# A change to a kernel

A Trainium2 kernel in raw Bass. Each change is traced through the code before it is run; then its result is given, and at the end why.

## The inputs

From the reference program:

~~~python
D_MODEL = 1024
BATCH = 1
SEQ = 512
DEPTH = 1
DEC_BATCH = 8
DEC_SEQ = 1
PAST_LEN = 512
PAGE_SIZE = 128
SSD_HEADS = 16
SSD_HEAD_DIM = 64
SSD_WIDTH = SSD_HEADS * SSD_HEAD_DIM
SSD_GROUPS = 2
SSD_STATE = 128
SSD_CONV = 4
SSD_CONV_DIM = SSD_WIDTH + 2 * SSD_GROUPS * SSD_STATE
SSD_CHUNK = 128
SC_WIDTH = 512
SC_CONV = 3
SB_HEADS = 8
SB_HEAD_DIM = 64
SB_WIDTH = SB_HEADS * SB_HEAD_DIM
SB_BLOCK = 128
SB_BIAS_INIT = -6.0
N_BRANCHES = 3
D_FF = 2816
EPS = 1e-6
IN_SPLITS = (N_BRANCHES * D_MODEL, SSD_WIDTH, SSD_CONV_DIM, SSD_HEADS,
             SC_WIDTH, SC_WIDTH, SC_WIDTH, SB_WIDTH, SB_WIDTH, SB_WIDTH)
IN_COLS = sum(IN_SPLITS)
kernel_name = "hybrid_ssd_shortconv_stickbreaking_macaron_step"
~~~

The reference program's inputs, by name, type and shape:

~~~text
x_prompt: float32 [1, 512, 1024]
x_sample: float32 [8, 1, 1024]
cache_sb_k: float32 [1, 40, 128, 8, 64]
cache_sb_v: float32 [1, 40, 128, 8, 64]
page_table: int32 [8, 4]
state_ssd: float32 [1, 8, 16, 64, 128]
state_ssd_conv: float32 [1, 8, 3, 1536]
state_sc_conv: float32 [1, 8, 2, 512]
ffn1_norm: float32 [1, 1024]
ffn1_w_gate: float32 [1, 1024, 2816]
ffn1_w_up: float32 [1, 1024, 2816]
ffn1_w_down: float32 [1, 2816, 1024]
mix_norm: float32 [1, 1024]
w_in: float32 [1, 1024, 8720]
gate_bias: float32 [1, 3072]
ssd_conv_w: float32 [1, 4, 1536]
ssd_conv_b: float32 [1, 1536]
ssd_dt_bias: float32 [1, 16]
ssd_a_log: float32 [1, 16]
ssd_d: float32 [1, 16]
ssd_norm: float32 [1, 1024]
sc_conv_w: float32 [1, 3, 512]
sb_q_norm: float32 [1, 64]
sb_k_norm: float32 [1, 64]
sb_logit_bias: float32 [1, 8]
w_proj_a: float32 [1, 1024, 1024]
w_proj_b: float32 [1, 512, 1024]
w_proj_c: float32 [1, 512, 1024]
w_out: float32 [1, 1024, 1024]
ffn2_norm: float32 [1, 1024]
ffn2_w_gate: float32 [1, 1024, 2816]
ffn2_w_up: float32 [1, 1024, 2816]
ffn2_w_down: float32 [1, 2816, 1024]
~~~

## The kernel

This version passes the check below. Parts that the changes do not touch are left out, as marked.

~~~python
from contextlib import ExitStack
import concourse.bass as bass
from concourse import mybir
F32 = mybir.dt.float32
F32R = mybir.dt.float32r
I32 = mybir.dt.int32
ALU = mybir.AluOpType
ACT = mybir.ActivationFunctionType
AX_X = mybir.AxisListType.X
ds = bass.ds
P = 128
D = 1024
NP = 512
NS = 8
T = NP + NS
HALF = T // 2
DT = D // P
D_FF = 2816
FT = D_FF // P
EPS = 1e-6
HD = 64
SB_HEADS = 8
SB_T = SB_HEADS * HD // P
PAGES = 4
SSD_HEADS = 16
SSD_T = SSD_HEADS * HD // P
GROUPS = 2
GT = SSD_T // GROUPS
CH = NP // P
XBC_T = SSD_T + 2 * GROUPS
SC_T = 4
COL_GATE = 0
COL_Z = 3 * D
COL_XBC = COL_Z + D
COL_DT = COL_XBC + XBC_T * P
COL_SCB = COL_DT + SSD_HEADS
COL_SCC = COL_SCB + SC_T * P
COL_SCX = COL_SCC + SC_T * P
COL_Q = COL_SCX + SC_T * P
COL_K = COL_Q + SB_T * P
COL_V = COL_K + SB_T * P
KMAX = 8
STAGES = 4
SPLITS = 2
DOWN_K = [(0, 8), (8, 7), (15, 7)]
GATES = 3 * DT
G_PRE, G_K, G_V, G_POST = 4, NS, NS, 2
G_PREP = GATES - G_PRE - G_K - G_V - G_POST
G0_PREP = G_PRE + G_K
G0_V = G0_PREP + G_PREP
GATE_SLOTS = 4
SLOTS = 4
U_FFN1A, O_FFN1A = 0, 0
U_FFN1B, O_FFN1B = 2 * FT, 2 * FT
U_DT, O_DT = U_FFN1B + 3 * DT, O_FFN1B + DT
U_ATT, O_ATT = U_DT + 1, O_DT + 1
U_GATE, O_GATE = U_ATT + 8 * SB_T, O_ATT + 8 * SB_T
U_SSD, O_SSD = U_GATE + GATES - G_POST, O_GATE + GATES - G_POST
U_POST, O_POST = U_SSD + 3 * SC_T, O_SSD + 3 * SC_T
U_MERGE, O_MERGE = U_POST + G_POST, O_POST + G_POST
U_MERGE_A, O_MERGE_A = U_MERGE + DT, O_MERGE + 2 * DT
U_OUT, O_OUT = U_MERGE_A + DT, O_MERGE_A + DT
U_FFN2A, O_FFN2A = U_OUT + DT, O_OUT + DT
U_FFN2B, O_FFN2B = U_FFN2A + 2 * FT, O_FFN2A + 2 * FT
U_END = U_FFN2B + 3 * DT
SCORE_AT = [0, 512, 1024, 896]
SCORE_W = [512, 384, 256, 128]
SCORES = 1280
SCORE_PARTS = (slice(640, SCORES), slice(0, 640))
CONSTS = 6
class Signal:
    def __init__(self, sem, n):
        self.sem, self.n = sem, n
    def now(self, i, k=0):
        return self.n * i + (self.n + k + 1)
    def before(self, i, k=0):
        return self.n * i + (k + 1)
class Chain:
    def __init__(self, eng, sem):
        self.eng, self.sem, self.n, self.step = eng, sem, 0, 0
    def __call__(self, ins):
        ins.then_inc(self.sem, 1)
        self.n += 1
        self.eng.wait_ge(self.sem, self.n + self.step)
    def loop(self, i, per):
        self.step, self.first, self.per = per * i, self.n, per
    def end(self, turns):
        assert self.n == self.first + self.per, (self.n - self.first, self.per)
        self.step, self.n = 0, self.first + self.per * turns
def build(nc, ins, outs):
    ctx = ExitStack()
    with ctx:
        def sb(name, shape, dt=F32):
            return ctx.enter_context(nc.sbuf_tensor(name, shape, dt))
        def sem(name):
            return ctx.enter_context(nc.semaphore(name))
        ARENA = 128 * 1024
# ... lines 98 to 112 left out
        after = sb("after", [P, P])
# ... lines 114 to 125 left out
        ps = ctx.enter_context(nc.psum_tensor("ps", [P, 8, 512], F32))
        flat = ps[:, :, :].rearrange("p b c -> p (b c)")
        def plan(at, *tenants):
            made = []
            for name, shape, dt in tenants:
                size = 4
                for n in shape[1:]:
                    size *= n
                made.append(nc.alloc_sbuf_tensor_at(name, shape, dt, offset=arena_at + at))
                at += (size + 31) // 32 * 32
            assert at <= ARENA, (tenants[0][0], at, ARENA)
            return made + [at]
# ... lines 138 to 182 left out
        def x_tile(t):
            return xb[:, t, 0:NP]
        x_kept = nc.dram_tensor("x_kept", (P, DT, T), F32, kind="Internal").ap()
        bc_kept = nc.dram_tensor("bc_kept", (2 * GROUPS * NS, P), F32, kind="Internal").ap()
        q_kept = nc.dram_tensor("q_kept", (SB_T * NS, P), F32, kind="Internal").ap()
        gates_kept = nc.dram_tensor("gates_kept", (P, GATES, T), F32, kind="Internal").ap()
        row_e, row_s, row_l = sq[0:SSD_HEADS, :], sumsq[0:SSD_HEADS, :], cs_t[:, :]
        def acc(o):
            return ps[:, 2 * (o % 2):2 * (o % 2) + 2, 0:HALF]
        def halves(ap):
            return ap.rearrange("p (a b) -> p a b", a=2)
# ... lines 194 to 220 left out
        def signal(name, n):
            signals.append(Signal(sem(name), n))
            return signals[-1]
# ... lines 224 to 319 left out
        def kpm(w):
            return w.rearrange("l (k p) m -> (l p) k m", p=P)
        w = {n: kpm(ins[n]) for n in ("ffn1_w_gate", "ffn1_w_up", "ffn1_w_down", "w_in", "w_proj_a", "w_proj_bc", "w_out",
                                      "ffn2_w_gate", "ffn2_w_up", "ffn2_w_down")}
        def load_unit(u0, step, src, kt):
            s = u0 % STAGES
            nc.sync.wait_ge(unit_split, u0 + 1 + step)
            nc.sync.dma_start(stage[:, s, 0:kt, :], src).then_inc(w_landed[s], 16)
        def round_unit(u0, step, kt):
            s, r = u0 % STAGES, u0 % SPLITS
            nc.scalar.wait_ge(w_landed[s], 16 * (u0 // STAGES + 1) + 16 // STAGES * step)
            nc.scalar.wait_ge(unit_done, u0 + 1 + step)
            nc.scalar.activation(w_hi[:, r, 0:kt, :], stage[:, s, 0:kt, :], ACT.Copy).then_inc(hi_ready, 1)
        def rest_unit(u0, step, kt):
            s, r = u0 % STAGES, u0 % SPLITS
            nc.vector.wait_ge(hi_ready, u0 + 1 + step)
            nc.vector.tensor_tensor(w_lo[:, r, 0:kt, :], stage[:, s, 0:kt, :], w_hi[:, r, 0:kt, :].bitcast(F32),
                                    ALU.subtract).then_inc(unit_split, 1)
# ... lines 338 to 356 left out
        def evac_buffer(g):
            return (silu, prod)[g % 2]
        def take_gate(u0, o0, g, step=0):
            nc.vector.wait_ge(gate_kept[g % 2], 16 * (g // 2 + 1) + 8 * step)
            wait_unit(nc.vector, u0, step)
            nc.vector.tensor_tensor(halves(evac_buffer(g)[:, :]), acc(o0), halves(rstd[:, :]), ALU.mult
                                    ).then_inc(acc_read, 1)
        def keep_gate(o0, g, step=0):
            wait_output(nc.scalar, o0, step)
            nc.scalar.dma_start(gates_kept[:, ds(step + g, 1), :], evac_buffer(g)[:, :].unsqueeze(1)
                                ).then_inc(gate_kept[g % 2], 16)
        def gates_stored(eng, count):
            for b in range(2):
                eng.wait_ge(gate_kept[b], 16 + 8 * count)
        def xg(k):
            return xg_hi[:, k, :], xg_lo[:, k, :]
        def wait_unit(dve, u0, step=0):
            dve.wait_ge(unit_done, SPLITS + u0 + 1 + step)
        def wait_output(eng, o0, step=0):
            eng.wait_ge(acc_read, 2 + o0 + 1 + step)
        sc_gated = sem("sc_gated")
        sc_tail_copied = sem("sc_tail_copied")
        def wait_sctail(eng):
            eng.wait_ge(sc_tail_copied, SC_T)
        def branches_stored(eng):
            for written in state_written:
                eng.wait_ge(written, 16 * SC_T)
            eng.wait_ge(hfin_written[0], 16 * SSD_T)
            eng.wait_ge(out_written, 96)
# ... lines 386 to 389 left out
        def _(sp):
# ... lines 391 to 400 left out
            def ffn_loads(n, u_a, u_b):
                wg, wu, wd = w[f"ffn{n}_w_gate"], w[f"ffn{n}_w_up"], w[f"ffn{n}_w_down"]
                for j in range(n == 1, 4):
                    load_unit(u_a + j, 0, (wg, wu)[j % 2][:, :, j // 2 * P:j // 2 * P + P], DT)
                with sp.Fori(0, FT // 2 - 1) as i:
                    for j in range(4):
                        load_unit(u_a + 4 + j, 4 * i, (wg, wu)[j % 2][:, :, ds((i * 2 + j // 2 + 2) * P, P)], DT)
                with sp.Fori(0, 2) as i:
                    for j in range(12):
                        k0, kt = DOWN_K[j % 3]
                        load_unit(u_b + j, 12 * i, wd[:, k0:k0 + kt, ds((i * 4 + j // 3) * P, P)], kt)
# ... lines 412 to 420 left out
            def load_gate(g, step=0, first=U_GATE):
                load_unit(first + g, step, w["w_in"][:, :, ds(step * P + g * P, P)], DT)
            def load_sc(n):
                col = (COL_SCC, COL_SCX, COL_SCB)[n % 3] + n // 3 * P
                load_unit(U_SSD + n, 0, w["w_in"][:, :, col:col + P], DT)
            def load_pages(cache, i, b):
                for p in range(PAGES):
                    page = sp.value_load(table[0:1, ds(i * (SLOTS * PAGES) + b * PAGES + p, 1)], min_val=0,
                                         max_val=cache.shape[1] - 1)
                    sp.dma_start(pages[:, b, p, :], cache[0, ds(page, 1)].rearrange("o t h d -> (o t) (h d)")
                                 ).then_inc(page_landed[b], 16)
            sp.wait_ge(landed, 8 * 16)
            AHEAD = 4
# ... lines 434 to 460 left out
            def state_ap(dram, t):
                return dram[0, :, 2 * t:2 * t + 2].rearrange("b e p n -> (e p) b n")
            def load_state(t):
                k = t % 2
                if t >= 2:
                    sp.wait_ge(state_written[k], 16 * (t // 2))
                    sp.wait_ge(sample_done.sem, sample_done.now(0, t - 2))
                sp.dma_start(state[:, k, :, :], state_ap(ins["state_ssd"], t)).then_inc(state_landed[k], 16)
            def load_bc(g, k):
                rows = bc_kept[(GROUPS * k + g) * NS:(GROUPS * k + g + 1) * NS, :]
                sp.dma_start((bb, cbb)[k][:, :, :].rearrange("p b n -> p (b n)"),
                             rows.rearrange("b n -> (b n)").partition_broadcast(P)).then_inc(bc_landed[k], 16)
            def load_next(n):
                if n < 3 * SC_T:
                    load_sc(n)
                elif n < 3 * SC_T + G_POST:
                    load_gate(GATES - G_POST + n - 3 * SC_T, first=U_POST - (GATES - G_POST))
# ... lines 478 to 487 left out
            for t in range(SSD_T):
                for n in ((3,), (4, 5))[t % 2]:
                    load_next(t // 2 * 3 + n)
                if t == GT:
                    load_bc(1, 0)
                    sp.wait_ge(sample_done.sem, sample_done.now(0, t - 1))
# ... lines 494 to 521 left out
        def _(act):
            link = Chain(act, act_step)
            act.sem_inc(unit_done, SPLITS)
            def square(n, k):
                if n:
                    act.wait_ge(xg_ready, n * DT + k + 1)
                else:
                    act.wait_ge(x_landed[k], 16)
                if n or k >= 2:
                    act.wait_ge(sumsq_ready, n * DT + k - 1)
                nc.scalar.activation((sq, prod)[k % 2][:, :], x[:, k, :], ACT.Square).then_inc(sq_ready, 1)
            def inverse_rms(n):
                act.preload_act_table_set("natural_log_exp_and_others")
                act.wait_ge(stats_ready, n + 1)
                nc.scalar.activation(halves(rstd[:, :]), ps[:, 4:6, 0:HALF], ACT.Ln, bias=eps[:, 0:1], scale=1.0 / D
                                     ).then_inc(rms_ready, 1)
                act.wait_ge(rms_ready, n + 1)
                nc.scalar.activation(rstd[:, :], rstd[:, :], ACT.Exp, scale=-0.5).then_inc(rstd_ready, 1)
# ... lines 540 to 558 left out
            def ffn_b(n, u_b):
                for k in range(3 * DT):
                    if u_b + k + 1 < U_END:
                        round_unit(u_b + k + 1, 0, DOWN_K[(k + 1) % 3][1])
                    if k % 3 == 2 and n == 1:
                        square(1, k // 3)
# ... lines 565 to 576 left out
                def rms_inverse(k, dst):
                    act.wait_ge(qk_summed.sem, qk_summed.now(t, k))
                    link(nc.scalar.activation(halves(dst), ps[:, 4 + 2 * k:6 + 2 * k, 0:HALF], ACT.Ln,
                                              bias=eps[:, 0:1], scale=1.0 / HD))
                    nc.scalar.activation(dst, dst, ACT.Exp, scale=-0.5).then_inc(qk_root.sem, 1)
                def softplus_log(e):
                    for n, part in enumerate(SCORE_PARTS):
                        act.wait_ge(z_biased.sem, z_biased.now(t, 2 * e + n))
                        link(nc.scalar.activation(lg[:, e, part], zb[:, e, part], ACT.Abs))
                        link(nc.scalar.activation(lg[:, e, part], lg[:, e, part], ACT.Exp, scale=-1.0))
                        nc.scalar.activation(lg[:, e, part], lg[:, e, part], ACT.Ln, bias=one[:, 0:1]
                                             ).then_inc(log_ready.sem, 1)
                def weights(e):
                    act.wait_ge(tail_taken.sem, tail_taken.now(t, e))
                    nc.scalar.activation(zb[:, e, :], zb[:, e, :], ACT.Exp).then_inc(w_exped.sem, 1)
# ... lines 592 to 611 left out
            def pass_gate(g, step=0, first=(U_GATE, O_GATE)):
                round_unit(first[0] + g + 1, step, DT)
                keep_gate(first[1] + g, g, step)
            def round_gate(g):
                round_unit(U_GATE + g, 0, DT)
# ... lines 617 to 633 left out
            def silu_bc(g, part):
                for k in range(GROUPS):
                    act.wait_ge(bc_conved, GROUPS * g + k + 1)
                    nc.scalar.activation(part[:, k, :], part[:, k, :], ACT.Silu).then_inc(bc_silued, 1)
# ... lines 638 to 663 left out
            def pick(t, e):
                h = 2 * t + e
                act.wait_ge(cs_spread.sem, cs_spread.now(0, h - 2))
                nc.scalar.activation(heads_sel[e][:, :], ones[0:SSD_HEADS, :], ACT.Copy, scale=ident[0:SSD_HEADS, h:h + 1]
                                     ).then_inc(sel_ready.sem, 1)
            def decays(t, e):
                h = 2 * t + e
                act.wait_ge(cs_spread.sem, cs_spread.now(0, h))
                for c in range(CH):
                    last = nc.scalar.activation(gbuf[:, e, P * c:P * c + P], ps[:, (6, 4)[e], P * c:P * c + P],
                                                ACT.Relu, bias=cs_tok[:, c, h:h + 1], scale=-1.0)
                last.then_inc(seg_ready.sem, 1)
                nc.scalar.activation(csc[:, e, :], ps[:, (6, 4)[e], :], ACT.Exp).then_inc(ecs_ready.sem, 1)
                act.wait_ge(seg_ready.sem, seg_ready.now(0, h))
                nc.scalar.activation(gbuf[:, e, :], gbuf[:, e, :], ACT.Exp, scale=-1.0).then_inc(decay_ready.sem, 1)
# ... lines 679 to 690 left out
            def square_y(t):
                act.wait_ge(y_ready.sem, y_ready.now(0, t))
                act.wait_ge(sample_done.sem, sample_done.now(0, t))
                if t >= 2:
                    act.wait_ge(ysum_ready, t - 1)
                nc.scalar.activation(ysq[:, t % 2, :], zs[:, t, :], ACT.Square).then_inc(ysq_ready, 1)
# ... lines 697 to 700 left out
            for t in range(SSD_T):
# ... lines 702 to 716 left out
                if t % 2:
                    round_unit(u + 3, 0, DT)
                if t == GT:
                    act.wait_ge(out_written, 64)
                if t >= GT:
                    for n in range(2 * (t - GT), min(2 * (t - GT) + 2, SSD_T - 1)):
                        square_y(n)
            def split_y(first, src, n, tiles):
                act.wait_ge(yprod_ready, n + 1)
                nc.scalar.activation(y_hi[:, first:first + tiles, :], src, ACT.Copy).then_inc(yhi_ready, 1)
# ... lines 727 to 734 left out
            def open_gate(n):
                c = n // 2 if n < 2 * DT else n - 2 * DT
                column = (1 + n % 2) * DT + c if n < 2 * DT else c
                slot = n % GATE_SLOTS
                act.wait_ge(gate_landed[slot], 16 * (n // GATE_SLOTS + 1))
                nc.scalar.activation(gates[:, slot, :], gates[:, slot, :], ACT.Sigmoid, bias=gate_b[:, column:column + 1]
                                     ).then_inc(gate_open, 1)
            for c in range(DT):
# ... lines 743 to 745 left out
                if c == 0:
                    act.preload_act_table_set("natural_log_exp_and_others")
                    for g in range(GROUPS):
                        act.wait_ge(ysum_spread, g + 1)
                        link(nc.scalar.activation(halves(ysum[:, g, :]), ps[:, 4 + 2 * g:6 + 2 * g, 0:HALF], ACT.Ln,
                                                  bias=eps[:, 0:1], scale=1.0 / (GT * P)))
                        nc.scalar.activation(ysum[:, g, :], ysum[:, g, :], ACT.Exp, scale=-0.5).then_inc(yroot_ready, 1)
                if c in (2, 4):
                    g = c // 2 - 1
                    split_y(GT * g, zs[:, GT * g:GT * g + GT, :], 2 + g, GT)
            for c in range(DT):
                round_unit(U_MERGE_A + c + 1, 0, DT)
# ... lines 758 to 766 left out
        def _(dve):
# ... lines 768 to 776 left out
            def make_xg(c, n, count):
                nc.vector.tensor_scalar(xg_hi[:, c, :], x[:, c, :], norms[:, n, c:c + 1], None, ALU.mult
                                        ).then_inc(xg_hi_ready, 1)
                dve.wait_ge(xg_hi_ready, count + 1)
                nc.vector.scalar_tensor_tensor(xg_lo[:, c, :], x[:, c, :], norms[:, n, c:c + 1],
                                               xg_hi[:, c, :].bitcast(F32), ALU.mult, ALU.subtract
                                               ).then_inc(xg_ready, 1)
            def scaled(dst, o):
                return nc.vector.tensor_tensor(dst, acc(o), halves(rstd[:, :]), ALU.mult)
# ... lines 786 to 812 left out
            def add_to_x(c, o, factor, n):
                nc.vector.scalar_tensor_tensor(halves(x[:, c, :]), acc(o), factor, halves(x[:, c, :]),
                                               ALU.mult, ALU.add).then_inc(acc_read, 1)
                if n < 3:
                    wait_output(dve, o)
                    make_xg(c, n, n * DT + c)
            def ffn_b(n, u_b, o_b):
                for k in range(3 * DT):
                    if u_b + k + 1 < U_END:
                        rest_unit(u_b + k + 1, 0, DOWN_K[(k + 1) % 3][1])
                    if k % 3 == 2:
                        wait_unit(dve, u_b + k)
                        add_to_x(k // 3, o_b + k // 3, 0.5, 1 if n == 1 else 3)
# ... lines 826 to 846 left out
                def take(j, dst):
                    rest_unit(U_ATT + j + 1, up, DT)
                    wait_unit(dve, U_ATT + j, up)
                    scaled(dst, O_ATT + j).then_inc(acc_read, 1)
                def take_z(j):
                    take(3 + j, zs[:, ds(2 * t + j, 1), :].rearrange("p o (a b) -> p (o a) b", a=2))
                def take_x(j):
                    take(5 + j, xb[:, ds(3 * t + j, 1), 3:3 + T].rearrange("p o (a b) -> p (o a) b", a=2))
                def bias_z(e):
                    dve.wait_ge(scored.sem, scored.now(t, e))
                    for part in SCORE_PARTS:
                        nc.vector.tensor_scalar(zb[:, e, part], flat[:, 2048 + part.start:2048 + part.stop],
                                                sb_bias[:, ds(2 * t + e, 1)], None, ALU.add).then_inc(z_biased.sem, 1)
                def mask_diagonal(buf, part):
                    if part == 0:
                        tiles = buf[:, 896:1152].rearrange("p (j i) -> p j i", j=2)
                    else:
                        tiles = buf[:, 0:1024].rearrange("p (j i) -> p j i", j=2)[:, :, 0:P]
                    return nc.vector.tensor_tensor(tiles, tiles, strict[:, :].unsqueeze(1).broadcast_to([P, 2, P]),
                                                   ALU.mult)
                def softplus(e):
                    for n, part in enumerate(SCORE_PARTS):
                        dve.wait_ge(log_ready.sem, log_ready.now(t, 2 * e + n))
                        link(nc.vector.scalar_tensor_tensor(spl[:, e, part], zb[:, e, part], 0.0, lg[:, e, part],
                                                            ALU.max, ALU.add))
                        mask_diagonal(spl[:, e, :], n).then_inc(sp_ready.sem, 1)
                    link(nc.vector.scalar_tensor_tensor(zb[:, e, :], zb[:, e, :], 0.0, lg[:, e, :], ALU.min,
                                                        ALU.subtract))
                def take_tail(e):
                    dve.wait_ge(tail_summed.sem, tail_summed.now(t, e))
                    nc.vector.tensor_tensor(zb[:, e, :], zb[:, e, :], flat[:, 2048:2048 + SCORES], ALU.subtract
                                            ).then_inc(tail_taken.sem, 1)
                def mask_weights(e):
                    dve.wait_ge(w_exped.sem, w_exped.now(t, e))
                    mask_diagonal(zb[:, e, :], 0)
                    mask_diagonal(zb[:, e, :], 1).then_inc(w_ready.sem, 1)
# ... lines 883 to 926 left out
            def pass_gate(g, step=0, first=(U_GATE, O_GATE)):
                rest_unit(first[0] + g + 1, step, DT)
                take_gate(first[0] + g, first[1] + g, g, step)
            def conv(dst, t):
                link(nc.vector.tensor_scalar(dst, xb[:, t, 0:NP], conv_w[:, 0, t:t + 1], conv_w[:, 4, t:t + 1],
                                             ALU.mult, ALU.add))
                for k in range(1, 4):
                    last = nc.vector.scalar_tensor_tensor(dst, xb[:, t, k:k + NP], conv_w[:, k, t:t + 1], dst,
                                                          ALU.mult, ALU.add)
                    if k < 3:
                        link(last)
                return last
            R = SSD_HEADS
# ... lines 940 to 1065 left out
            def tile_xd(t):
                dve.wait_ge(xs_turned.sem, xs_turned.now(0, t))
                nc.vector.tensor_tensor(xd[:, t % 2, :, :].rearrange("p c (h d) -> p c h d", h=2),
                                        ps[:, 4, :].rearrange("p (c h d) -> p c h d", c=CH, h=2),
                                        dt_tok[:, :, 2 * t:2 * t + 2].unsqueeze(3).broadcast_to([P, CH, 2, HD]),
                                        ALU.mult).then_inc(xd_ready.sem, 1)
# ... lines 1072 to 1084 left out
            def head_g(t, e):
                dve.wait_ge(decay_ready.sem, decay_ready.now(0, 2 * t + e))
                nc.vector.tensor_tensor(gbuf[:, e, :], gbuf[:, e, :], cb[:, t // GT, :], ALU.mult
                                        ).then_inc(g_ready.sem, 1)
            def tile_y(t):
                x_t = x_tile(t)
                dve.wait_ge(y_summed.sem, y_summed.now(0, t))
                link(nc.vector.scalar_tensor_tensor(x_t, x_t, ssd_cols[:, 0, t:t + 1], ps[:, 7, :], ALU.mult, ALU.add))
                nc.vector.tensor_tensor(zs[:, t, 0:NP], zs[:, t, 0:NP], x_t, ALU.mult).then_inc(y_ready.sem, 1)
            def sample_y(t):
                dve.wait_ge(cs_state_ready.sem, cs_state_ready.now(0, t))
                link(nc.vector.tensor_reduce(ydec[:, :], stmp[:, :, :], AX_X, ALU.add))
                link(nc.vector.scalar_tensor_tensor(ydec[:, :], cdec[:, t, :], ssd_cols[:, 0, t:t + 1], ydec[:, :],
                                                    ALU.mult, ALU.add))
                nc.vector.tensor_tensor(zs[:, t, NP:T], zs[:, t, NP:T], ydec[:, :], ALU.mult
                                        ).then_inc(sample_done.sem, 1)
            def sc_unit(it, j):
                u, o = U_SSD + 3 * it + j, O_SSD + 3 * it + j
                wait_unit(dve, u)
                if j == 0:
                    nc.vector.tensor_tensor(halves(silu[:, :]), acc(o), halves(rstd_2), ALU.mult).then_inc(acc_read, 1)
                    wait_output(dve, o)
                elif j == 1:
                    nc.vector.tensor_tensor(halves(scx[:, 2:2 + T]), acc(o), halves(silu[:, :]), ALU.mult
                                            ).then_inc(acc_read, 1)
                    wait_output(dve, o)
                else:
                    nc.vector.tensor_tensor(halves(yb[:, it, :]), acc(o), halves(prod[:, :]), ALU.mult
                                            ).then_inc(acc_read, 1)
            def sc_conv(it):
                nc.vector.tensor_copy(sctail[:, it, :], scx[:, NP:2 + T]).then_inc(sc_tail_copied, 1)
                link(nc.vector.tensor_scalar(prod[:, 0:NP], scx[:, 0:NP], sc_w[:, 0, it:it + 1], None, ALU.mult))
                for n in range(1, 3):
                    link(nc.vector.scalar_tensor_tensor(prod[:, 0:NP], scx[:, n:n + NP], sc_w[:, n, it:it + 1],
                                                        prod[:, 0:NP], ALU.mult, ALU.add))
                link(nc.vector.tensor_scalar(prod[:, NP:T], scx[:, 2 + NP:2 + T], sc_w[:, 2, it:it + 1], None,
                                             ALU.mult))
                for n in range(2):
                    link(nc.vector.scalar_tensor_tensor(prod[:, NP:T], scprev[:, it, n, :],
                                                        sc_w[:, n, it:it + 1], prod[:, NP:T], ALU.mult, ALU.add))
                link(nc.vector.tensor_tensor(prod[:, :], prod[:, :], rstd[:, :], ALU.mult))
            for t in range(SSD_T):
                it = t // 2
                u = U_SSD + 3 * it
                tile_xd(t)
                if t:
                    tile_y(t - 1)
                if t and t % 2 == 0:
                    sc_unit(it - 1, 2)
                tile_states(t)
                head_g(t, 0)
                head_g(t, 1)
                rest_unit(u + 1 + t % 2, 0, DT)
                if t:
                    sample_y(t - 1)
                sc_unit(it, t % 2)
                if t % 2:
                    rest_unit(u + 3, 0, DT)
                    sc_conv(it)
            sc_unit(SC_T - 1, 2)
            tile_y(SSD_T - 1)
            def low_y(first, src, n, tiles):
                dve.wait_ge(yhi_ready, n + 1)
                nc.vector.tensor_tensor(y_lo[:, first:first + tiles, :], src,
                                        y_hi[:, first:first + tiles, :].bitcast(F32), ALU.subtract).then_inc(y_split, 1)
            dve.wait_ge(state_written[0], 16 * SC_T)
            nc.vector.drain().then_inc(yprod_ready, 1)
            rest_unit(U_POST + 1, 0, DT)
            low_y(8, yb[:, :, :], 0, 4)
            sample_y(SSD_T - 1)
            take_gate(U_POST, O_POST, GATES - 2)
            branches_stored(dve)
            nc.vector.drain().then_inc(yprod_ready, 1)
            rest_unit(U_MERGE, 0, DT)
            low_y(12, yc[:, :, :], 1, 4)
            take_gate(U_POST + 1, O_POST + 1, GATES - 1)
            gates_stored(dve, GATES)
            for c in range(DT):
                rest_unit(U_MERGE + c + 1, 0, DT)
                for n, (done, dst) in enumerate(((b_done, part[:, c, :]), (unit_done, silu[:, :]))):
                    dve.wait_ge(gate_open, 2 * c + n + 1)
                    dve.wait_ge(done, c + 1 if n == 0 else SPLITS + U_MERGE + c + 1)
                    nc.vector.tensor_tensor(halves(dst), acc(O_MERGE + n), halves(gates[:, (2 * c + n) % GATE_SLOTS, :]),
                                            ALU.mult).then_inc(acc_read, 1)
                wait_output(dve, O_MERGE + 2 * c + 1)
                link(nc.vector.tensor_tensor(part[:, c, :], part[:, c, :], silu[:, :], ALU.add))
                if c in (1, 3):
                    g = c // 2
                    dve.wait_ge(yroot_ready, g + 1)
                    for t in range(GT * g, GT * g + GT):
                        last = nc.vector.scalar_tensor_tensor(zs[:, t, :], zs[:, t, :], ssd_cols[:, 1, t:t + 1],
                                                              ysum[:, g, :], ALU.mult, ALU.mult)
                    last.then_inc(yprod_ready, 1)
                if c in (2, 4):
                    g = c // 2 - 1
                    low_y(GT * g, zs[:, GT * g:GT * g + GT, :], 2 + g, GT)
            for c in range(DT):
                total = (prod, silu)[c % 2]
                rest_unit(U_MERGE_A + c + 1, 0, DT)
                dve.wait_ge(gate_open, 2 * DT + c + 1)
                wait_unit(dve, U_MERGE_A + c)
                if c >= 2:
                    dve.wait_ge(m_ready, c - 1)
                nc.vector.tensor_tensor(halves(total[:, :]), acc(O_MERGE_A + c),
                                        halves(gates[:, (2 * DT + c) % GATE_SLOTS, :]), ALU.mult).then_inc(acc_read, 1)
                wait_output(dve, O_MERGE_A + c)
                nc.vector.tensor_tensor(total[:, :], total[:, :], part[:, c, :], ALU.add
                                        ).then_inc(merged, 1)
                dve.wait_ge(m_hi_ready, c + 1)
                nc.vector.tensor_tensor(m_lo[:, c, :], total[:, :], m_hi[:, c, :].bitcast(F32), ALU.subtract
                                        ).then_inc(m_ready, 1)
            dve.wait_ge(x_back, 16 * DT)
            for c in range(DT):
                rest_unit(U_OUT + c + 1, 0, DT)
                wait_unit(dve, U_OUT + c)
                add_to_x(c, O_OUT + c, 1.0, 2)
            ffn_a(2, U_FFN2A, O_FFN2A)
            ffn_b(2, U_FFN2B, O_FFN2B)
        @block.gpsimd
        def _(pool):
            link = Chain(pool, pool_step)
            link(nc.gpsimd.memset(ones[:, :], 1.0))
            link(nc.gpsimd.memset(ident[:, :], 0.0))
            nc.gpsimd.affine_select(out=ident[:, :], in_=ident[:, :], compare_op=ALU.not_equal, fill=1.0, base=0,
                                    pattern=[[-1, P]], channel_multiplier=1).then_inc(consts_set, 1)
            nc.gpsimd.affine_select(out=upto[:, :], in_=ones[:, :], compare_op=ALU.is_ge, fill=0.0, base=0,
                                    pattern=[[1, P]], channel_multiplier=-1).then_inc(consts_set, 1)
            nc.gpsimd.affine_select(out=after[:, :], in_=ones[:, :], compare_op=ALU.is_ge, fill=0.0, base=-1,
                                    pattern=[[-1, P]], channel_multiplier=1).then_inc(consts_set, 1)
            def add_squares(n):
                for k in range(DT):
                    pool.wait_ge(sq_ready, n * DT + k + 1)
                    if k == 0:
                        nc.gpsimd.tensor_copy(sumsq[:, :], sq[:, :]).then_inc(sumsq_ready, 1)
                    else:
                        pool.wait_ge(sumsq_ready, n * DT + k)
                        nc.gpsimd.tensor_tensor(sumsq[:, :], sumsq[:, :], (sq, prod)[k % 2][:, :], ALU.add
                                                ).then_inc(sumsq_ready, 1)
                    if n == 1:
                        pool.dma_start(x_kept[:, k, :], x[:, k, :]).then_inc(x_saved, 16)
            add_squares(0)
            for name, tile in (("gate_b", gate_b[:, :]), ("conv_w", conv_w[:, :, :]), ("sc_w", sc_w[:, :, :]),
                               ("qk_g", qk_g[:, :]), ("ssd_cols", ssd_cols[:, :, :]), ("ssd_rows", ssd_rows[:, :]),
                               ("table", table[:, :])):
                pool.dma_start(tile, ins[name]).then_inc(landed, 16)
            pool.dma_start(sb_bias[:, :], ins["sb_bias"].partition_broadcast(P)).then_inc(landed, 16)
            pool.wait_ge(stats_ready, 1)
            add_squares(1)
            pool.wait_ge(landed, 8 * 16)
            pool.wait_ge(yc_ready.sem, yc_ready.now(SB_T - 1))
            pool.wait_ge(conv_in, 32)
            def tap(k):
                return conv_w[:, k, :].unsqueeze(2).broadcast_to([P, XBC_T, NS])
            link(nc.gpsimd.tensor_tensor(cdec[:, :, :], sprev[:, :, 0, :], tap(0), ALU.mult))
            for src, k in ((sprev[:, :, 1, :], 1), (sprev[:, :, 2, :], 2), (xb[:, :, 3 + NP:3 + T], 3)):
                link(nc.gpsimd.tensor_tensor(ctmp[:, :, :], src, tap(k), ALU.mult))
                link(nc.gpsimd.tensor_tensor(cdec[:, :, :], cdec[:, :, :], ctmp[:, :, :], ALU.add))
            nc.gpsimd.tensor_tensor(cdec[:, :, :], cdec[:, :, :], tap(4), ALU.add).then_inc(cdec_conved, 1)
            pool.wait_ge(qb_landed, 16)
            with pool.Fori(0, NS // SLOTS) as i:
                for b in range(SLOTS):
                    pool.wait_ge(page_landed[b], 64 * i + 64)
                    tiles = pages[:, b, :, :].rearrange("p g (t f) -> p g t f", f=P)
                    query = qb[:, :, ds(SLOTS * i + b, 1), :].rearrange("p t o f -> p (o t) f")
                    nc.gpsimd.tensor_tensor(tiles, tiles, query.unsqueeze(1).broadcast_to([P, PAGES, SB_T, P]),
                                            ALU.mult).then_inc(kq_ready.sem, 1)
            pool.wait_ge(kq_ready.sem, kq_ready.now(NS // SLOTS - 1, SLOTS - 1))
            e2 = expand[:, :, :].rearrange("h t m -> h (t m)")
            link(nc.gpsimd.memset(e2, 1.0))
            link(nc.gpsimd.affine_select(out=e2, in_=e2, compare_op=ALU.is_ge, fill=0.0, base=0,
                                         pattern=[[1, SSD_T * P]], channel_multiplier=-HD))
            nc.gpsimd.affine_select(out=e2, in_=e2, compare_op=ALU.is_ge, fill=0.0, base=HD - 1,
                                    pattern=[[-1, SSD_T * P]], channel_multiplier=HD).then_inc(expand_set, 1)
            link(nc.gpsimd.memset(own[:, :, :], 0.0))
            link(nc.gpsimd.memset(token_rows[:, :], 0.0))
            for b in range(SLOTS):
                rows = slice(32 * b, 32 * b + 32)
                nc.gpsimd.affine_select(out=own[rows, :, :], in_=own[rows, :, :], compare_op=ALU.not_equal, fill=1.0,
                                        base=-SB_HEADS * b, pattern=[[-1, SB_HEADS], [0, HD]], channel_multiplier=1)
                last = nc.gpsimd.memset(token_rows[rows, b:b + 1], 1.0)
            last.then_inc(own_set, 1)
            pool.wait_ge(bc_row_ready, 1)
            pool.dma_start(bc_kept, bc_row[:, :]).then_inc(bc_row_kept, 16)
            def add_y(t):
                total = ysum[:, t // GT, :]
                pool.wait_ge(ysq_ready, t + 1)
                if t % GT == 0:
                    nc.gpsimd.tensor_copy(total, ysq[:, t % 2, :]).then_inc(ysum_ready, 1)
                else:
                    pool.wait_ge(ysum_ready, t)
                    nc.gpsimd.tensor_tensor(total, total, ysq[:, t % 2, :], ALU.add).then_inc(ysum_ready, 1)
            pool.wait_ge(pvd_done.sem, pvd_done.now(NS // SLOTS - 1, SLOTS - 1))
            pool.wait_ge(prep_a, 6)
            pool.wait_ge(bc_silued, 4)
            pool.wait_ge(prep_d, 7)
            pool.wait_ge(xdd_ready, 1)
            def cs_state(t):
                pool.wait_ge(state_ready.sem, state_ready.now(0, t))
                pool.wait_ge(sample_done.sem, sample_done.now(0, t - 1))
                if t % GT == 0:
                    pool.wait_ge(bc_landed[1], 16 * (t // GT + 1))
                nc.gpsimd.tensor_tensor(stmp[:, :, :], state[:, t % 2, :, :], cbb[:, :, :], ALU.mult
                                        ).then_inc(cs_state_ready.sem, 1)
            for t in range(SSD_T):
                pool.wait_ge(xd_ready.sem, xd_ready.now(0, t))
                pool.wait_ge(states_ready.sem, states_ready.now(0, t - 1))
                nc.gpsimd.tensor_tensor(xde[:, :, :].rearrange("p c (h d) -> p c h d", h=2),
                                        xd[:, t % 2, :, :].rearrange("p c (h d) -> p c h d", h=2),
                                        to_end[:, :, 2 * t:2 * t + 2].unsqueeze(3).broadcast_to([P, CH, 2, HD]),
                                        ALU.mult).then_inc(xde_ready.sem, 1)
                for e in range(2):
                    pool.wait_ge(ecs_ready.sem, ecs_ready.now(0, 2 * t + e))
                    nc.gpsimd.tensor_tensor(csc[:, e, :], csc[:, e, :], ct[:, t // GT, :], ALU.mult
                                            ).then_inc(csc_ready.sem, 1)
                if t == GT + 1:
                    cs_state(t - 1)
                k = t % 2
                if t % GT == 0:
                    pool.wait_ge(bc_landed[0], 16 * (t // GT + 1))
                link(nc.gpsimd.tensor_tensor(outer[:, :, :], bb[:, :, :],
                                             xdd[:, t, :].unsqueeze(2).broadcast_to([P, NS, P]), ALU.mult))
                pool.wait_ge(state_decayed.sem, state_decayed.now(0, t))
                nc.gpsimd.tensor_tensor(state[:, k, :, :], state[:, k, :, :], outer[:, :, :], ALU.add
                                        ).then_inc(state_ready.sem, 1)
                if t != GT:
                    cs_state(t)
                if t >= GT:
                    for n in range(2 * (t - GT), 2 * (t - GT) + 2):
                        add_y(n)
            def load_back(n):
                c = n // 2 if n < 2 * DT else n - 2 * DT
                g = (1 + n % 2) * DT + c if n < 2 * DT else c
                slot = n % GATE_SLOTS
                if n >= GATE_SLOTS:
                    wait_output(pool, O_MERGE + n - GATE_SLOTS)
                pool.dma_start(gates[:, slot, :], gates_kept[:, g, :]).then_inc(gate_landed[slot], 16)
            pool.wait_ge(y_split, 2)
            gates_stored(pool, GATES - G_POST)
            for n in range(GATE_SLOTS):
                load_back(n)
            gates_stored(pool, GATES)
            for n in range(GATE_SLOTS, GATES):
                load_back(n)
            pool.wait_ge(y_split, 4)
            add_squares(2)
        @block.tensor
        def _(pe):
            def stats(n):
                pe.wait_ge(sumsq_ready, DT * (n + 1))
                for h in range(2):
                    mm = nc.tensor.matmul(ps[:, 4 + h, 0:HALF], ones[:, :], sumsq[:, h * HALF:(h + 1) * HALF],
                                          start=True, stop=True)
                mm.then_inc(stats_ready, 1)
            def ffn(n, u_a, o_a, u_b, o_b):
                for j in range(4):
                    multiply_unit(u_a + j, 0, o_a + j, 0, DT, xg,
                                  ready=(lambda k: (xg_ready, 2 * (n - 1) * DT + k + 1)) if j == 0 else None)
                    if j == 0:
                        stats(2 * (n - 1))
                with pe.Fori(0, FT // 2 - 1) as i:
                    for j in range(4):
                        multiply_unit(u_a + 4 + j, 4 * i, o_a + 4 + j, 4 * i, DT, xg)
                with pe.Fori(0, 2) as i:
                    for j in range(12):
                        k0, kt = DOWN_K[j % 3]
                        multiply_unit(u_b + j, 12 * i, o_b + j // 3, 4 * i, kt,
                                      lambda k: (hid_hi[:, k0 + k, :], hid_lo[:, k0 + k, :]), j % 3 == 0, j % 3 == 2,
                                      ready=(lambda k: (hid_ready, (n - 1) * FT + k0 + k + 1)) if j < 3 else None)
            pe.wait_ge(consts_set, CONSTS)
            ffn(1, U_FFN1A, O_FFN1A, U_FFN1B, O_FFN1B)
            multiply_unit(U_DT, 0, O_DT, 0, DT, xg, ready=lambda k: (xg_ready, DT + k + 1))
            stats(1)
            with pe.Fori(0, SB_T) as t:
                def unit(j):
                    multiply_unit(U_ATT + j, 8 * t, O_ATT + j, 8 * t, DT, xg)
                def head_sums(k, src):
                    pe.wait_ge(qk_squared.sem, qk_squared.now(t, k))
                    if k == 0:
                        pe.wait_ge(tail_taken.sem, tail_taken.before(t, 1))
                    else:
                        pe.wait_ge(yc_ready.sem, yc_ready.before(t))
                    for h in range(2):
                        mm = nc.tensor.matmul(ps[:, 4 + 2 * k + h, 0:HALF], blocks[:, :],
                                              src[:, h * HALF:(h + 1) * HALF], start=True, stop=True)
                    mm.then_inc(qk_summed.sem, 1)
                def scores(e):
                    pe.wait_ge(qk_normed.sem, qk_normed.now(t, 1))
                    if e:
                        pe.wait_ge(tail_taken.sem, tail_taken.now(t, 0))
                    rows = slice(HD * e, HD * e + HD)
                    for j in range(CH):
                        mm = nc.tensor.matmul(flat[:, 2048 + SCORE_AT[j]:2048 + SCORE_AT[j] + SCORE_W[j]],
                                              kh[rows, P * j:P * j + P], qh[rows, P * j:NP], start=True, stop=True)
                    mm.then_inc(scored.sem, 1)
                def tails(e):
                    for j in reversed(range(CH)):
                        if j in (3, 1):
                            pe.wait_ge(sp_ready.sem, sp_ready.now(t, 2 * e + (j == 1)))
                        at = SCORE_AT[j]
                        mm = nc.tensor.matmul(flat[:, 2048 + at:2048 + at + SCORE_W[j]], after[:, :],
                                              spl[:, e, at:at + SCORE_W[j]], start=True, stop=j == CH - 1)
                        for later in range(j + 1, CH):
                            skip = P * (later - j)
                            mm = nc.tensor.matmul(flat[:, 2048 + at + skip:2048 + at + SCORE_W[j]], ones[:, :],
                                                  spl[:, e, SCORE_AT[later]:SCORE_AT[later] + SCORE_W[later]],
                                                  start=False, stop=later == CH - 1)
                    mm.then_inc(tail_summed.sem, 1)
                def values(e):
                    pe.wait_ge(w_ready.sem, w_ready.now(t, e))
                    pe.wait_ge(v_tok_ready.sem, v_tok_ready.now(t))
                    cols = slice(HD * e, HD * e + HD)
                    for j in range(CH):
                        mm = nc.tensor.matmul(ps[cols, 7, P * j:NP], v_tok[:, j, cols],
                                              zb[:, e, SCORE_AT[j]:SCORE_AT[j] + SCORE_W[j]],
                                              start=j == 0, stop=j == CH - 1)
                    mm.then_inc(pv_done.sem, 1)
                unit(0)
                unit(1)
                head_sums(0, sq)
                unit(2)
                head_sums(1, prod)
                unit(3)
                scores(0)
                unit(4)
                wait_output(pe, O_ATT + 2, 8 * t)
                pe.wait_ge(qk_root.sem, qk_root.now(t, 1))
                for c in range(CH):
                    mm = nc.tensor.transpose(ps[:, 7, P * c:P * c + P], vr[:, P * c:P * c + P], ident[:, :])
                mm.then_inc(v_turned.sem, 1)
                tails(0)
                unit(5)
                scores(1)
                unit(6)
                values(0)
                tails(1)
                unit(7)
                values(1)
            def gate(g, step=0, first=(U_GATE, O_GATE)):
                multiply_unit(first[0] + g, step, first[1] + g, step, DT, xg)
            nc.tensor.transpose(ps[0:SB_T * NS, 4, 0:P], qdec[:, :, :].rearrange("p t b -> p (t b)"), ident[:, :]
                                ).then_inc(q_turned, 1)
            for g in range(G_PRE):
                gate(g)
            with pe.Fori(0, NS // SLOTS) as i:
                for b in range(SLOTS):
                    gate(G_PRE + b, SLOTS * i)
            R = SSD_HEADS
            pe.wait_ge(prep_d, 3)
            for c in range(CH):
                for bank, src in ((4, dt_t), (5, la_t)):
                    mm = nc.tensor.transpose(ps[:, bank, R * c:R * c + R], src[:, P * c:P * c + P], ident[0:R, 0:R])
            mm.then_inc(prep_p, 1)
            gate(G0_PREP)
            pe.wait_ge(prep_d, 4)
            lt = la_tok[:, :, :].rearrange("p c h -> p (c h)")
            nc.tensor.matmul(ps[:, 4, 0:CH * R], upto[:, :], lt, start=True, stop=True)
            nc.tensor.matmul(ps[:, 7, 0:CH * R], ones[:, :], lt, start=True, stop=True).then_inc(prep_p, 1)
            pe.wait_ge(spd_ready, 1)
            W8 = NS * SB_HEADS
            for g in range(PAGES):
                for later in range(g, PAGES):
                    mm = nc.tensor.matmul(ps[:, 6, W8 * g:W8 * g + W8], (after if later == g else ones)[:, :],
                                          spd[:, later, :, :].rearrange("p b h -> p (b h)"), start=later == g,
                                          stop=later == PAGES - 1)
            mm.then_inc(taild_ready, 1)
            gate(G0_PREP + 1)
            pe.wait_ge(cdec_ready, 1)
            pe.wait_ge(wd_raw, 1)
            nc.tensor.transpose(ps[0:2 * GROUPS * NS, 6, 0:P], cdec[:, SSD_T:XBC_T, :].rearrange("p t b -> p (t b)"),
                                ident[:, :]).then_inc(bc_turned, 1)
            pe.wait_ge(prep_d, 5)
            for c in range(CH):
                nc.tensor.transpose(ps[0:R, 4, P * c:P * c + P], cs_tok[:, c, :], ident[:, :])
            pe.wait_ge(expand_set, 1)
            pe.wait_ge(prep_a, 4)
            for t in range(SSD_T):
                mm = nc.tensor.matmul(ps[:, 5, 2 * NS * t:2 * NS * t + 2 * NS], expand[:, t, :],
                                      dtda_t[:, :, :].rearrange("p k b -> p (k b)"), start=True, stop=True)
            mm.then_inc(prep_p, 1)
            pe.wait_ge(wd_ready, 1)
            pe.wait_ge(prep_a, 6)
            with pe.Fori(0, NS // SLOTS) as i:
                for b in range(SLOTS):
                    gate(G0_V + b, SLOTS * i)
                    pe.wait_ge(page_landed[b], 64 * i + 64 * (NS // SLOTS + 1))
                    pe.wait_ge(wd4_ready.sem, wd4_ready.now(i))
                    rows = slice(4 * SB_HEADS * b, 4 * SB_HEADS * (b + 1))
                    for g in range(PAGES):
                        mm = nc.tensor.matmul(ps[rows, 7, :], wd4[:, g, :],
                                              pages[:, b, g, :], start=g == 0, stop=g == PAGES - 1)
                    mm.then_inc(pvd_done.sem, 1)
            pe.wait_ge(bc_silued, 4)
            pe.wait_ge(prep_d, 7)
            pe.wait_ge(bc_row_ready, 1)
            for g in range(GROUPS):
                for c in range(CH):
                    mm = nc.tensor.transpose(ps[:, 4 + g, P * c:P * c + P], bt[:, g, P * c:P * c + P], ident[:, :])
                mm.then_inc(b_turned, 1)
            def score_bc(g):
                for c in range(CH):
                    cols = slice(P * c, P * c + P)
                    mm = nc.tensor.matmul(ps[:, 6 + g, cols], bt[:, g, cols], ct[:, g, cols], start=True, stop=True)
                mm.then_inc(cb_made, 1)
            score_bc(0)
            pe.wait_ge(own_v_ready, NS // SLOTS)
            score_bc(1)
            pe.wait_ge(b_tok_ready, GROUPS)
            for i in range(NS // SLOTS):
                for t in range(SB_T):
                    mm = nc.tensor.matmul(ps[:, 5, SLOTS * (SB_T * i + t):SLOTS * (SB_T * i + t + 1)],
                                          own_v[:, i, P * t:P * t + P], token_rows[:, :], start=True, stop=True)
            mm.then_inc(v_summed, 1)
            pe.wait_ge(cb_ready, GROUPS)
            def spread(t, e):
                pe.wait_ge(sel_ready.sem, sel_ready.now(0, 2 * t + e))
                for n, part in enumerate((cs_hi, cs_lo)):
                    mm = nc.tensor.matmul(ps[:, (6, 4)[e], :], heads_sel[e][:, :], part[:, 0:NP], start=n == 0,
                                          stop=n == 1)
                mm.then_inc(cs_spread.sem, 1)
            def turn(t):
                pe.wait_ge(xs_ready.sem, xs_ready.now(t // SLOTS, t % SLOTS))
                if t:
                    pe.wait_ge(g_ready.sem, g_ready.now(0, 2 * t - 1))
                    pe.wait_ge(csc_ready.sem, csc_ready.now(0, 2 * t - 1))
                for c in range(CH):
                    mm = nc.tensor.transpose(ps[:, 4, P * c:P * c + P], x_tile(t)[:, P * c:P * c + P], ident[:, :])
                mm.then_inc(xs_turned.sem, 1)
            turn(0)
            spread(0, 0)
            for t in range(SSD_T):
# ... lines 1515 to 1523 left out
                for c in range(CH):
                    mm = nc.tensor.matmul(ps[:, 5, P * c:P * c + P], b_tok[:, t // GT, c, :], xde[:, c, :], start=True,
                                          stop=True)
                mm.then_inc(states_ready.sem, 1)
# ... lines 1528 to 1569 left out
            with pe.Fori(0, DT // 2) as i:
                for c in range(2):
                    multiply_unit(U_MERGE_A + c, 2 * i, O_MERGE_A + c, 2 * i, DT,
                                  lambda k: (y_hi[:, k, :], y_lo[:, k, :]), ready=lambda k: (y_split, 3 + k // GT))
            with pe.Fori(0, 2) as i:
                for j in range(4):
# ... lines 1576 to 1578 left out
def kernel(**inputs):
# ... lines 1580 to 1583 left out
    def cols(v):
        return v.reshape(-1, P).T
    def flat(parts):
        return np.ascontiguousarray(np.stack(parts, 1))
    tok = np.concatenate([a["x_prompt"].reshape(-1, D), a["x_sample"].reshape(-1, D)], 0)
    laid = {
# ... lines 1590 to 1594 left out
        "qk_g": np.ascontiguousarray(np.stack([np.tile(a["sb_q_norm"][0], 2), np.tile(a["sb_k_norm"][0], 2)], 1)),
# ... lines 1596 to 1610 left out
    ins = {k: nc.dram_tensor("in_" + k, v.shape, mybir.dt.from_np(v.dtype), kind="ExternalInput").ap()
           for k, v in laid.items()}
    outs = {k: nc.dram_tensor("out_" + k, s, F32, kind="ExternalOutput").ap() for k, s in shapes.items()}
    build(nc, ins, outs)
    r = run(nc, [{"in_" + k: v for k, v in laid.items()}], core_ids=[0]).results[0]
    def tokens(name):
        v = r["out_" + name].transpose(2, 1, 0).reshape(T, -1)
        return v[:NP], v[NP:]
# ... lines 1619 to 1628 left out
~~~

## The check

Each version is built for the chip and then run in the instruction-level simulator with its race detector on. The run must end, and the outputs must be finite and agree with the reference within bounds. A version can fail by a data race, a semaphore race, a deadlock, NaN or inf, wrong values, a read of memory that it has not written, or a refusal by the build. The simulator fills memory that was never written with NaN and refuses most reads of bytes that still belong to an earlier tile.

## Change 1, to the kernel above

~~~diff
--- before.py
+++ after.py
@@ -1296,7 +1296,7 @@
                     pool.wait_ge(ecs_ready.sem, ecs_ready.now(0, 2 * t + e))
                     nc.gpsimd.tensor_tensor(csc[:, e, :], csc[:, e, :], ct[:, t // GT, :], ALU.mult
                                             ).then_inc(csc_ready.sem, 1)
-                if t == GT + 1:
+                if t:
                     cs_state(t - 1)
                 k = t % 2
                 if t % GT == 0:
@@ -1306,7 +1306,7 @@
                 pool.wait_ge(state_decayed.sem, state_decayed.now(0, t))
                 nc.gpsimd.tensor_tensor(state[:, k, :, :], state[:, k, :, :], outer[:, :, :], ALU.add
                                         ).then_inc(state_ready.sem, 1)
-                if t != GT:
+                if t == SSD_T - 1:
                     cs_state(t)
                 if t >= GT:
                     for n in range(2 * (t - GT), 2 * (t - GT) + 2):
~~~

### Trace

1. Hunk 1: the early call `cs_state(t - 1)` in the Pool loop now runs for every t ≥ 1, not only t = 5. Hunk 2: the late call `cs_state(t)` now runs only for t = 7, not for all t ≠ 4. Touched: `stmp`, `state[:, t % 2]`, `cbb`; semaphores `state_ready`, `sample_done`, `bc_landed[1]`, `cs_state_ready`, and indirectly `xde_ready`, `csc_ready`, `state_landed`, `state_decayed`. No new shape, operand or allocation.

2. Counts. SSD_T = 8, GT = 4. Old: late calls 0–3, early call 4 in trip 5, late calls 5–7. New: early calls 0–6 in trips 1–7, late call 7 in trip 7. Eight increments of `cs_state_ready`, in order 0..7, both times. Each `cs_state(t)` keeps its waits, so the wait values still pair with the same increments.

3. Can the moved call hang? `cs_state(t-1)` in trip t now follows `pool.wait_ge(xd_ready..now(0, t))`, `states_ready..now(0, t - 1)` and `ecs_ready..now(0, 2 * t + e)`. Its only printed consumer is `sample_y(t - 1)` in DVE trip t, after `tile_xd(t)`, `tile_y(t - 1)`, `tile_states(t)`, `head_g(t, 0..1)` and `rest_unit`.
- `xd_ready(t)` comes from `tile_xd(t)`, earlier than `sample_y(t - 1)` on DVE.
- `ecs_ready(2t+e)` comes from `decays(t, e)`, which issues the `ecs_ready` activation before the `decay_ready` one; `head_g(t, e)` already waits for the latter ahead of `sample_y(t - 1)`.
- `states_ready(t-1)` needs `xde` of trip t-1, written before.
None of these lies behind `sample_y(t - 1)`.

4. What DVE needs from Pool before `sample_y(t - 1)`: `tile_y(t-1)` needs `y_summed(t-1)`; `tile_states(t)` presumably needs `states_ready(t)`, hence `xde(t)`. `xde(t)` and `csc(t)` are issued in trip t before the early call, so the call cannot hold them. `tile_states` and the PE and ACT loop bodies are partly left out, as is the producer of `state_decayed`.

5. The call's own waits, by trip. Trip 1, `cs_state(0)`: `state_ready` of t = 0 from Pool trip 0; `sample_done.now(0, -1)` = n + 0, the same value as before; `bc_landed[1] ≥ 16`. Trip 3, `cs_state(2)`: `sample_done` of t = 1, given in DVE trip 2, which needs `cs_state(1)` from Pool trip 2. Trip 5, `cs_state(4)`: `bc_landed[1] ≥ 32`, unmoved. Trip 7: `cs_state(6)` waits for `sample_y(5)` (DVE trip 6); the late `cs_state(7)` waits for `sample_y(6)` (DVE trip 7), fed by the early call of the same trip. Each chain steps back one trip and ends.

6. Work behind the early call in trip t: `outer`, the wait on `state_decayed(t)`, `add_y`. `load_state(t)` waits for `sample_done.now(0, t - 2)`, that is DVE trip t-1, fed by `cs_state(t-2)` in Pool trip t-1, before that trip's `state_decayed` wait. If the unseen producer of `state_decayed(t)` sits after `sample_y(t-1)`, `cs_state(t-1)` is issued before Pool waits for it. `add_y(n)` in trip t needs `square_y(n)` and `sample_done(n)`: trip 4 has n = 0, 1; trip 6 has 4, 5, with `sample_y(5)` fed by the early call of trip 6; trip 7 has 6, 7, with `cs_state(7)` placed above `add_y`. All producers precede.

7. Is `state[:, (t-1) % 2]` overwritten while the later read runs? The reload is `load_state(t+1)`: `sp.wait_ge(sample_done.sem, sample_done.now(0, t - 2))` evaluates to `sample_y(t-1)`, which itself waits on `cs_state_ready(t-1)`, incremented by the reading instruction. The next Pool write of that slot, in trip t+1, waits on `state_decayed(t+1)`, whose unseen producer works on the reloaded slot. The add in trip t writes the other slot. The DMA stays behind the read.

8. `stmp`: written by `cs_state(t)` after `sample_done(t-1)`, read by `tensor_reduce` in `sample_y(t)` after `cs_state_ready(t)`. Both waits travel with the call.

9. Is `cbb` replaced by group 1 before `cs_state(3)`, now in trip 4, has read group 0? SP at `t == GT` runs `load_bc(1, 0)` into `bb`, then `sp.wait_ge(sample_done.sem, sample_done.now(0, t - 1))`, which is `sample_y(3)`, ordered after `cs_state(3)`. The `cbb` load itself is in the lines left out after that wait. Cycle test: Pool trip 4 runs `cs_state(3)` before `bc_landed[0] ≥ 32`; DVE's `rest_unit(u + 1)` in trip 4 needs unit 7, and SP issues `load_next(t // 2 * 3 + n)` for n up to 8 by t = 3 and 9 at t = 4, before its wait. SP is released.

10. Neighbours on Pool. The Trainium skill, "GPSIMD Engine Reference", warns that consecutive Pool instructions are not a barrier. The call now sits between the `csc` products and the `outer` product; it shares no buffer name with either. The reverse hazard: the state add of trip t-1 reads `outer`, and trip t overwrites it. The old calls' `state_ready` waits ordered these (the late call's, and in trip 5 the early call's); now the early `cs_state(t-1)` waits on the same `state_ready(t-1)` before the `outer` write, for every t from 1 to 7, including trip 5. Still ordered. `bb`, read by the linked `outer` product, is unaffected.

11. Weighing: counts match, no cycle appears in the printed waits, and every moved access carries its semaphores. The riskiest new access is the later read of `state[:, (t-1) % 2]` and `cbb`, closed by the `sample_done` waits in `load_state` and at `t == GT` on SP. Residual doubt lies in the unprinted PE, ACT and SP lines. The version is expected to pass.

Verdict before the run: it passes the check (chance of passing: 88 in 100).

### Result

The version passed the check.

## Why change 1 passed

A near version deadlocked:

~~~text
DeadlockException: Deadlock detected!
simulate(): machine quiescent with 24 timeline(s) still parked — deadlock:
  Core 0: DVE waits for PL, PL waits for ACT, ACT waits for DVE.
  The program has branches, so an instruction said to be still to come may never run.
  Core 0: DVE is stuck at I-4271 (TensorReduce, kernel.py:1096): cs_state_ready (Sem224) is 9 and must be >= 10. PL I-5016 (TensorTensor, kernel.py:1286) would add 1, but comes 3 instructions after I-5012, where PL is stuck.
[cut]
~~~

From that version to this one:

~~~diff
--- before.py
+++ after.py
@@ -1307,8 +1307,9 @@
                 nc.gpsimd.tensor_tensor(state[:, k, :, :], state[:, k, :, :], outer[:, :, :], ALU.add
                                         ).then_inc(state_ready.sem, 1)
+                if t == SSD_T - 1:
+                    cs_state(t)
                 if t >= GT:
                     for n in range(2 * (t - GT), 2 * (t - GT) + 2):
                         add_y(n)
-            cs_state(SSD_T - 1)
             def load_back(n):
                 c = n // 2 if n < 2 * DT else n - 2 * DT
~~~

The riskiest place is the last tile. Pool runs its stream in order, and `add_y(n)` blocks on `ysq_ready`, which `square_y` gives only after `act.wait_ge(sample_done.sem, sample_done.now(0, t))`. That increment comes from `sample_y`, whose `tensor_reduce` waits on `cs_state_ready`. So `cs_state(n)` must stand ahead of `add_y(n)` on Pool. With the early call this holds for n up to 6: trips 4 to 7 run `add_y` for 0–1, 2–3, 4–5, 6–7, after `cs_state(3)`, `(4)`, `(5)`, `(6)`. Only n = 7 needs a call in its own trip, and `if t == SSD_T - 1: cs_state(t)` places it above the `add_y` loop.

The near version put `cs_state(SSD_T - 1)` after the loop, behind `add_y(7)`. Its message shows the cycle: DVE at I-4271 has `cs_state_ready` at 9 and needs 10, one increment short, and Pool's I-5016, which would add it, stands 3 instructions after I-5012, where Pool waits for ACT. I-5012 is likely in `add_y(7)`, and ACT is likely in `square_y(7)`, waiting for `sample_y(7)`; the excerpt names neither. In the original kernel `if t != GT: cs_state(t)` gave the same protection.

The rule comes from the code and the message: a producer must not sit behind a same-engine wait that depends on its consumer. The pass is a simulator result; the chip is not run.

The trace in hindsight. The forecast was right. Step 6 decided it: "trip 7 has 6, 7, with `cs_state(7)` placed above `add_y`" is the order that the near version lost. Steps 3, 4, 6, 7 and 9 rested partly on left-out lines: the ACT and PE loop bodies, `tile_states` ("presumably needs `states_ready(t)`"), the producer of `state_decayed`, and the second `cbb` load. The pass settles, for the simulator, that these lines close no cycle and that the race detector reported nothing on `state`, `stmp`, `cbb` or `outer`.

To carry over. When a producer call is delayed by one trip in an engine's loop, trace the last trip apart: check that the final call stands ahead of every wait on that engine that depends, through other engines, on its consumer.
